# A change to a kernel

A Trainium2 kernel in raw Bass. Each change is traced through the code before it is run; then its result is given, and at the end why.

## The inputs

From the reference program:

~~~python
D_MODEL = 2048
BATCH = 1
SEQ = 512
DEPTH = 1
HEAD_DIM = 64
N_Q_HEADS = 16
N_KV_HEADS = 4
Q_PER_KV = N_Q_HEADS // N_KV_HEADS
ATTN_WIDTH = N_Q_HEADS * HEAD_DIM
KV_WIDTH = N_KV_HEADS * HEAD_DIM
WINDOW = 128
BLOCK = 128
ROPE_THETA = 500000.0
ROT_DIM = HEAD_DIM // 4
CONV_WIDTH = D_MODEL // 2
CONV_K = 3
N_MEM = 256
X_HEADS = 4
X_HEAD_DIM = 128
X_WIDTH = X_HEADS * X_HEAD_DIM
D_FF = -(-8 * D_MODEL // (3 * 256)) * 256
IN_SIZES = (ATTN_WIDTH, KV_WIDTH, KV_WIDTH, CONV_WIDTH, CONV_WIDTH, CONV_WIDTH, D_MODEL, D_MODEL)
IN_WIDTH = sum(IN_SIZES)
EPS = 1e-6
kernel_name = "hybrid_swa_sink_shortconv_gated_merge"
_drawn_inputs = setup_inputs
def setup_inputs(seed: int = 0) -> dict:
    key = jax.random.key(seed)
    ks = jax.random.split(key, 20)
    f32 = jnp.float32
    def nrm(k, shape, scale):
        return jax.random.normal(k, shape, f32) * scale
    L, D = DEPTH, D_MODEL
    return {
        "x": nrm(ks[0], (BATCH, SEQ, D), 1.0),
        "mem": nrm(ks[1], (BATCH, N_MEM, D), 1.0),
        "g_mix": 1.0 + nrm(ks[2], (L, D), 0.02),
        "w_in": nrm(ks[3], (L, D, IN_WIDTH), D ** -0.5),
        "conv_w": nrm(ks[4], (L, CONV_K, CONV_WIDTH), CONV_K ** -0.5),
        "sinks": nrm(ks[5], (L, N_Q_HEADS), 0.5),
        "w_attn_o": nrm(ks[6], (L, ATTN_WIDTH, D), ATTN_WIDTH ** -0.5),
        "w_conv_o": nrm(ks[7], (L, CONV_WIDTH, D), CONV_WIDTH ** -0.5),
        "w_out": nrm(ks[8], (L, D, D), D ** -0.5),
        "g_xattn": 1.0 + nrm(ks[9], (L, D), 0.02),
        "g_mem": 1.0 + nrm(ks[10], (L, D), 0.02),
        "w_xq": nrm(ks[11], (L, D, X_WIDTH), D ** -0.5),
        "w_xkv": nrm(ks[12], (L, D, 2 * X_WIDTH), D ** -0.5),
        "w_xo": nrm(ks[13], (L, X_WIDTH, D), X_WIDTH ** -0.5),
        "g_ffn": 1.0 + nrm(ks[14], (L, D), 0.02),
        "w_gate_up": nrm(ks[15], (L, D, 2 * D_FF), D ** -0.5),
        "w_down": nrm(ks[16], (L, D_FF, D), D_FF ** -0.5),
        "g_final": 1.0 + nrm(ks[17], (D,), 0.02),
    }
def setup_inputs(seed=0):
    import zlib
    import numpy as np
    out = dict(_drawn_inputs(seed))
    spreads = {}
    factors = {'g_mix': 2.914,
     'sinks': 64.0,
     'g_xattn': 8.0,
     'g_mem': 8.0,
     'g_ffn': 14.119,
     'g_final': 7.987}
    for name, (base, spread) in spreads.items():
        noise = np.random.default_rng([zlib.crc32(name.encode()), seed]).standard_normal(out[name].shape)
        drawn = base * np.exp(spread * noise) if base else spread * noise
        out[name] = __import__('jax').numpy.asarray(drawn.astype(out[name].dtype))
    for name, factor in factors.items():
        out[name] = (out[name] * factor).astype(out[name].dtype)
    return out
~~~

## The kernel

This version passes the check below. Parts that the changes do not touch are left out, as marked.

~~~python
from contextlib import ExitStack
from dataclasses import dataclass
import numpy as np
import concourse.bass as bass
from concourse import mybir
F32 = mybir.dt.float32
F32R = mybir.dt.float32r
ACT = mybir.ActivationFunctionType
ALU = mybir.AluOpType
P = 128
D = 2048
SEQ = 512
NMEM = 256
KT = D // P
TT = SEQ // P
MT = NMEM // P
HD = 64
# ... lines 18 to 24 left out
CT = CONV // P
TAPS = 3
XH = 4
XHD = 128
FF = -(-8 * D // (3 * 256)) * 256
HT = FF // P
CK = 4
SK = 16
DB = 8
EPS = 1e-6
NEG = -3.0e38
# ... lines 36 to 52 left out
B_DOWN = B_U0 + KT
# ... lines 54 to 63 left out
G_DOWN = G_U0 + 1
G_LAST = G_DOWN + 8
RAW = 4
SPL = 4
KP = KT // 2
TH = SEQ // 2
BLOCKS = HT - 4
# ... lines 71 to 73 left out
def x_units(k):
    first = [(3 * max(b - 1, 0) + 1) // 2 for b in (k, k + 1)]
# ... lines 76 to 87 left out
class Stage:
# ... lines 89 to 118 left out
    def number(self, name, b):
        return 14 * self.base + product_counts(self.blocks)[0][name, b]
    def halves(self):
        return 14 * (self.base + self.blocks)
# ... lines 123 to 128 left out
def build(nc, x, mem, g_mix, w_in, conv_w, sinks, w_attn_o, w_conv_o, w_out, g_xattn, g_mem,
          w_xq, w_xkv, w_xo, g_ffn, w_gate_up, w_down, g_final, rope, out):
    with ExitStack() as ctx:
        def sem(name):
            return ctx.enter_context(nc.semaphore(name))
        KB = 1024
        base = -(-nc.sbuf_base // 32) * 32
        size = 200 * KB + 7552
        ctx.enter_context(nc.sbuf_tensor("arena", [P, size + base - nc.sbuf_base], mybir.dt.uint8))
        def at(name, off, shape, dt=F32):
            return nc.alloc_sbuf_tensor_at(name, shape, dt, offset=base + off)
        h_both = at("h_both", 0, [P, 2, KT, SEQ], F32R)
        h_hi, h_lo = h_both[:, 0, :, :], h_both[:, 1, :, :]
        raw = at("raw", 64 * KB, [P, RAW, 2, 512])
        w_hi = at("w_hi", 80 * KB, [P, SPL, 512], F32R)
        w_lo = at("w_lo", 88 * KB, [P, SPL, 512], F32R)
# ... lines 145 to 177 left out
        m_f_ = [at(f"m{n}_f", o_ * KB, [P, KP, 2, TH])[:, :, 1, :] for n, o_ in ((1, 160), (2, 176))]
        u_pair = at("u_pair", 0, [P, KT, 2, 2, TH], F32R)
        s_res = at("s_res", 128 * KB, [P, 16, 2, SEQ], F32R)
        braw = [at(f"braw{i}", (64, 96)[i] * KB, [P, 4, KP, P]) for i in range(2)]
        gate_t = at("gate_t", 112 * KB, [P, 2, 2, SEQ])
        up_t = at("up_t", 120 * KB, [P, 2, 2, SEQ])
# ... lines 184 to 190 stand in the diff
        snap_c = at("snap_c", 194 * KB, [P, 2, TH])
        ybuf = at("ybuf", 196 * KB, [P, 2, SEQ])
        o = 200 * KB
        rbc = at("rbc", o, [P, SEQ]); o += 2 * KB
        pt_hi = at("pt_hi", o, [P, 2, 2, P], F32R); ssq = at("ssq", o, [P, SEQ]); o += 2 * KB
        mask = at("mask", o, [P, 256]); o += KB
        ident = at("ident", o, [P, P]); o += 512
# ... lines 198 to 203 left out
        rcol = at("rcol", o + 32, [P, TT])
        rtm = at("rtm", o + 64, [P, TT])
# ... lines 206 to 208 left out
        rtp = at("rtp", o + 192, [P, TT])
# ... lines 210 to 216 left out
        snap_a = ssq[:, :].rearrange("p (a n) -> p a n", a=2)
# ... lines 218 to 220 left out
        w_slots = [[w[:, i, :].rearrange("p (k n) -> p k n", k=4) for i in range(4)] for w in (w_hi, w_lo)]
# ... lines 222 to 226 left out
        def operand(st, name, kp):
            if name in ("P1", "P2", "P4"):
                kt, t2 = 2 * kp + (name != "P1"), int(name == "P4")
                if st is mix:
                    return u_pair[:, kt, t2, :, :].rearrange("p a n -> p (a n)"), u_pair[:, kt, t2, 0, :]
                return h_both[:, t2, kt, :], h_both[:, t2, kt, 0:TH]
            both = st.sums[{"Q5": 0, "P6": 1, "P7": 2, "P3": 3}[name]]
            return both[:, kp, :, :].rearrange("p a n -> p (a n)"), both[:, kp, 0, :]
        def weights(name, b):
            return braw[b % 2][:, {"P1": 0, "Q5": 0, "P6": 0, "P4": 0, "P7": 1, "P2": 2, "P3": 3}[name], :, :]
        def merged_place(k):
            return mrg_t[:, (k + KP) % KT, :, :]
        def act_place(i):
# ... lines 240 to 245 stand in the diff
        acc_dram = nc.dram_tensor("residual_spilled", [4, P, 4, SEQ], F32, kind="Internal").ap()
        x_dram = nc.dram_tensor("x_spilled", [P, KT, SEQ], F32, kind="Internal").ap()
        y_dram = nc.dram_tensor("branches_spilled", [KT, P, 2, SEQ], F32, kind="Internal").ap()
        mrg_dram = nc.dram_tensor("merged_spilled", [KT, P, SEQ], F32, kind="Internal").ap()
        bank = [ctx.enter_context(nc.psum_tensor(f"bank{i}", [P, 512], F32)) for i in range(8)]
        A, B = bank[0:4], bank[4:8]
        def banks(g):
            if g < G_OPROJ:
                return B if g >= G_CONV or g == 1 else A
            return B if (g - G_OPROJ) % 2 else A
        X_FIRST = {0: (4,), 1: (5,), 2: (6,), 3: (7,)}
        X_STEPS = {7: (8, 9), 8: (10, 11), 11: (12, 13), 12: (14, 15)}
        def x_bank(m):
            return bank[m] if m < 8 else B[m % 4]
        def x_before(m):
            return m - 3
        def regions(X, Y):
            return [[bk[:, :].rearrange("p (a n) -> p a n", a=2) for bk in pair]
                    for pair in ((X[0], X[3]), (X[1], Y[0]), (X[2], Y[1]))]
# ... lines 265 to 271 left out
        s_raw = [sem(f"raw_loaded{i}") for i in range(RAW)]
        s_hi = sem("weights_hi_ready")
        s_lo = sem("weights_lo_ready")
        s_used = sem("weights_used")
        s_done = sem("bank_done")
        s_freed = sem("bank_freed")
# ... lines 278 to 283 left out
        s_rcol = sem("x_rstd_ready")
# ... lines 285 to 310 left out
        s_sqr = sem("squares_ready")
# ... lines 312 to 336 left out
        s_ald = [sem(f"residual_reloaded{c}") for c in range(4)]
# ... lines 338 to 347 left out
        ffn = Stage(KT, BLOCKS, 0, ffn_snap, G_U0, B_DOWN, 0, *regions(B, A), s_both,
                    *ffn_slots, *block_sems)
        down = [Stage(KT + BLOCKS + DB * i, DB, 0, ffn_snap, G_DOWN + 4 * i + 3, B_DOWN + 4 * CK * (i + 1), 4 + 12 * i, *regions(B, A),
# ... lines 351 to 353 left out
        def quad_forms(i, n):
# ... lines 355 to 359 left out
            both = down[i].sums[m]
            return d_sum4 if n == 6 else d_sums[i][m], both[:, :, 0, :], both[:, :, 1, :]
        s_qld = s_x
# ... lines 363 to 365 left out
        s_add = [sem(f"residual_added{i}") for i in range(2)]
# ... lines 367 to 377 left out
        s_gy = sem("attention_then_conv_branch_gated")
        s_msp = [sem(f"merged_spilled{i}") for i in range(2)]
        s_mld = [sem(f"merged_loaded{n}") for n in range(7)]
        s_upp = sem("hidden_ready")
        s_ahi = sem("hidden_hi_ready")
# ... lines 383 to 390 stand in the diff
        s_v = sem("vector_step")
        block = ctx.enter_context(nc.Block())
        @block.sync
        def _(sp):
            sp.dma_start(x_nat[:, 0, :], x[0, 0:P, :]).then_inc(s_x[0], 16)
# ... lines 396 to 402 left out
            def load(n0, per, i, c, w, row, col):
                n = n0 + c
                free = 2 * (n - RAW) + 2
                if i is None:
                    if n >= RAW:
                        sp.wait_ge(s_lo, free)
                    src = w[row:row + 256, col:col + 512].rearrange("(b p) n -> p b n", p=P)
                    sp.dma_start(raw[:, n % RAW, :, :], src).then_inc(s_raw[n % RAW], 16)
                else:
                    need = sp.to_reg(i * (2 * per) + free)
                    src = w[bass.ds(row, 256), bass.ds(col, 512)].rearrange("(b p) n -> p b n", p=P)
                    sp.dma_start(raw[:, n % RAW, :, :], src).wait_op(s_lo, need, "sem-ge").then_inc(s_raw[n % RAW], 16)
# ... lines 415 to 433 left out
            def gate_load(b, q):
                if b == 0:
                    sp.wait_ge(s_lo, B_OPROJ + 7 * CT + 2 * q + 2)
                elif b == 1:
                    sp.wait_ge(s_mslo, 14)
                else:
                    sp.wait_ge(mix.lo, mix.number(("P7", "P4", "P3")[0 if q == 1 else 2 if q == 3 else 1], b - 2) + 2)
                col = (GA0, GC0)[q % 2] + b * P
                sp.dma_start(braw[b % 2][:, q, :, :], gates[q // 2][:, :, col:col + P]).then_inc(mix.raw[b % 2][q], 16)
# ... lines 443 to 447 left out
            def merged_load(n):
                k = range(4 * n, 4 * n + 4) if n < 3 else range(n + 9, n + 10)
                if n < 3:
                    sp.wait_ge(mix.used, mix.number(("Q5", "P6", "P7")[n], KT - 1) + 2)
                else:
                    sp.wait_ge(mix.used, mix.halves())
                for t in k[-2:]:
                    sp.wait_ge(s_msp[t % 2], 16 * (t // 2 + 1))
                first = (k[0] + KP) % KT
# ... lines 457 to 473 left out
            wgu, wd = w_gate_up[0], w_down[0]
# ... lines 475 to 478 left out
            halves = wgu.rearrange("(k e p) n -> e p k n", e=2, p=P)
            def block_load(b, q):
                if b == 0:
                    sp.wait_ge(s_lo, B_U0 + 8 + 2 * q + 2)
# ... lines 483 to 487 left out
                else:
                    sp.wait_ge(ffn.lo, ffn.number(("P7", "P4", "P3")[0 if q == 1 else 2 if q == 3 else 1], b - 2) + 2)
                col = (4 + b) * P + FF * (q % 2)
                sp.dma_start(braw[b % 2][:, q, :, :], halves[q // 2][:, :, col:col + P]).then_inc(ffn.raw[b % 2][q], 16)
# ... lines 492 to 496 left out
            def act_load(i):
                st = (ffn, *down)[i // CK]
                sp.wait_ge(ffn.used, st.number("Q5", st.blocks - 1) + 2)
# ... lines 500 to 503 left out
                sp.dma_start(act_place(i)[:, 1, :].bitcast(F32), hid_dram[act_tile(i)]).then_inc(s_hld[i % CK], 16)
            def quad_load(i, n):
                st = (ffn, *down)[i]
                h0, e, t2 = (CK + SK) * i + CK, n % 2, n // 2
                sp.wait_ge(ffn.used, st.number(("P1", "P2", "P6", "P4")[n], st.blocks - 1) + 2)
                for p in range(2):
                    sp.wait_ge(s_hsp[p], 16 * ((h0 + SK) // 2))
                dst = raw_21 if n == 2 else quad_forms(i, (0, 2, None, 5)[n])[0]
                src = hid_dram[h0:h0 + SK].rearrange("(k e) p (t n) -> e t p k n", e=2, t=2)[e, t2]
                sp.dma_start(dst, src).then_inc(s_qld[n], 16)
            def down_load(i, p):
                row, col = (CK + SK) * i * P + 256 * (p % 2), 512 * (p // 2)
                src = wd[row:row + 256, col:col + 512].rearrange("(b p) n -> p b n", p=P)
                n = (B_DOWN + 4 * CK * i) // 2 + p
                if p < RAW:
                    st = (ffn, *down)[i]
                    sp.wait_ge(ffn.lo, st.number("P7" if p == 1 else "P3" if p == 3 else "P4", st.blocks - 2) + 2)
                else:
                    sp.wait_ge(s_lo, 2 * (n - RAW) + 2)
                sp.dma_start(raw[:, n % RAW, :, :], src).then_inc(s_raw[n % RAW], 16)
            def down_block_load(i, b, q):
                st, before = down[i], (ffn, *down)[i]
                if b == 0:
                    sp.wait_ge(s_lo, B_DOWN + 4 * CK * i + 8 + 2 * q + 2)
                else:
                    last, n = (before, before.blocks - 1) if b == 1 else (st, b - 2)
                    sp.wait_ge(ffn.lo, last.number(("P7", "P4", "P3")[0 if q == 1 else 2 if q == 3 else 1], n) + 2)
# ... lines 531 to 554 stand in the diff
                for p in range(RAW, 8):
                    down_load(i, p)
                for q in range(4):
                    down_block_load(i, 0, q)
# ... lines 559 to 569 stand in the diff
            pool.memset(mask[:, :], 0.0).then_inc(s_const0, 1)
            pool.memset(ones[:, :], 1.0).then_inc(s_const, 1)
            pool.wait_ge(s_const0, 2)
            pool.affine_select(out=ident[:, :], in_=ident[:, :], compare_op=ALU.not_equal, fill=1.0,
                               base=0, pattern=[[-1, P]], channel_multiplier=1).then_inc(s_const, 1)
            pool.affine_select(out=mask[:, :], in_=mask[:, :], compare_op=ALU.is_gt, fill=NEG,
# ... lines 576 to 582 left out
            def branch_spill(n):
                kind, c = divmod(n, 4)
                pool.wait_ge(s_freed, 4 * (G_OPROJ + n) + 4)
                pool.dma_start(y_dram[4 * c:4 * c + 4].rearrange("j p a n -> p j a n")[:, :, kind, :],
                               tile4[:, :, :]).then_inc(s_ysp[n % 2], 16)
# ... lines 588 to 594 left out
            for i in range(2):
                pool.wait_ge(s_freed, 4 * (G_OPROJ + 7) + 2 * i + 2)
                pool.dma_start(y_dram[12 + 2 * i:14 + 2 * i].rearrange("j p a n -> p j a n")[:, :, 1, :],
                               tile4[:, 2 * i:2 * i + 2, :]).then_inc(s_ysp[i], 16)
# ... lines 599 to 607 left out
            pool.wait_ge(mix.used, mix.halves())
# ... lines 609 to 611 left out
            for c in range(4):
                pool.wait_ge(s_hs, 4 * c + 4)
                pool.dma_start(acc_dram[c], acc[:, 4 * c:4 * c + 4, :]).then_inc(s_asp[c], 16)
# ... lines 615 to 617 left out
            def group_added(u, c):
                pool.wait_ge(s_freed, 4 * (G_DOWN + (u // 12) * 4 + c) + 4)
                for g, t in enumerate((gate_t, up_t)):
                    pool.dma_start(acc_dram[c][:, 2 * g:2 * g + 2, :], t[:, u % 2, :, :], accum_op=ALU.add).then_inc(s_add[u % 2], 16)
            def block_added(st, b):
                pool.wait_ge(st.gf, st.base + b + 1)
                pool.dma_start(acc_dram[b // 2][:, 2 * (b % 2), :], gate_t[:, b % 2, 0, :], accum_op=ALU.add).then_inc(s_add[b % 2], 16)
                pool.wait_ge(st.uf, st.base + b + 1)
                pool.dma_start(acc_dram[b // 2][:, 2 * (b % 2) + 1, :], up_t[:, b % 2, 0, :], accum_op=ALU.add).then_inc(s_add[b % 2], 16)
# ... lines 627 to 633 left out
            pool.wait_ge(ffn.used, down[1].halves())
            pool.dma_start(gfin[:, :], g_final.partition_broadcast(P)).then_inc(s_gfin, 16)
        @block.tensor
        def _(pe):
            def wait_block(b0, per, i, k):
                pe.wait_ge(s_lo, b0 + k + 1 + (i * per if i is not None else 0))
            def columns(bk, k, n, hi, lo, width=SEQ, wait_bank=None, first=0):
                s = (first + k) % SPL
                for j in range(4):
# ... lines 643 to 648 left out
                    mm = pe.matmul(o_, w_lo[:, s, c], hi, start=False, stop=(k == n - 1))
# ... lines 650 to 653 left out
            def rows(bk, k, n, hi, lo, tiles, inc, wait_bank=None):
                s = k % SPL
                for j in tiles:
# ... lines 657 to 661 left out
                    mm = pe.matmul(bk[j][:, :], lo[:, c], w_hi[:, s, :], start=False, stop=(k == n - 1))
# ... lines 663 to 668 left out
            def square_sums(bk, n):
                pe.wait_ge(s_sqa, n)
                for t in range(TT):
                    mm = pe.matmul(bk[:, t:t + 1], ssq[:, t * P:(t + 1) * P], ones[:, 0:1], start=True, stop=True)
                mm.then_inc(s_sum, 1)
            def broadcast_rstd(bk, n):
                pe.wait_ge(s_rcol, n)
                for t in range(TT):
                    mm = pe.matmul(bk[:, t * P:(t + 1) * P], rcol[:, t:t + 1].to_broadcast([P, P]), ident[:, :],
# ... lines 678 to 680 left out
            def x_in(m):
                t, kg = divmod(m, 4)
# ... lines 683 to 686 left out
                for q in range(4):
                    k = 4 * kg + q
                    mm = pe.transpose(x_bank(m)[:, q * P:(q + 1) * P], x_nat[:, t, k * P:(k + 1) * P], ident[:, :])
# ... lines 690 to 697 left out
            def qkv_transposes(g, t):
                pe.wait_ge(s_stage, 4 * g + t + 1)
                src = stage[:, t, :, :].rearrange("p h d -> p (h d)") if g < 2 else kdup[:, t, :, :, :].rearrange("p h a d -> p (h a d)")
                for q in range(4):
                    mm = pe.transpose(banks(g)[t][:, q * P:(q + 1) * P], src[:, q * P:(q + 1) * P], ident[:, :])
# ... lines 703 to 727 left out
            def scores(u):
# ... lines 729 to 733 left out
                for e in range(2):
                    q, ks = slice(n * P, (n + 1) * P), slice((n - 1) * P + c0, (n + 1) * P)
                    pe.matmul((S0, S1)[e][:, c0:256], q_s[:, p, e, q], k_hi[:, p // 2, ks], start=True, stop=False)
                    mm = pe.matmul((S0, S1)[e][:, c0:256], q_s[:, p, e, q], k_lo[:, p // 2, ks], start=False, stop=True)
# ... lines 738 to 792 left out
            def product(st, name, b):
# ... lines 794 to 849 left out
                def wide():
                    for half in range(2):
# ... lines 852 to 854 left out
                        for q in range(4):
                            both, _ = operand(st, name, 4 * half + q)
                            mm = pe.matmul(r, st.slot_hi[st.slot(n + half)][:, q, :], both, start=(not on and half == 0 and q == 0),
# ... lines 858 to 860 left out
                def narrow():
                    for half in range(2):
                        pe.wait_ge(st.lo, n + half + 1)
                        for q in range(4):
                            _, u_h = operand(st, name, 4 * half + q)
                            mm = pe.matmul(r[:, 1, :], st.slot_lo[st.slot(n + half)][:, q, :], u_h, start=False,
# ... lines 867 to 876 left out
            def products(st):
                product(st, "P1", 0)
                product(st, "Q5", 0)
                for b in range(st.blocks):
                    for name, n in cycle_products(b, st.blocks):
                        product(st, name, n)
            def blocks_freed(st, c):
                end = st.base + st.blocks
                def f(j):
                    if c == 0:
                        pe.wait_ge((st.g2, st.u1, st.g1, st.g2)[j], end if j == 3 else end - 1)
                    elif j < 2:
                        pe.wait_ge((st.u1, st.g1)[j], end)
                    else:
                        pe.wait_ge(s_freed, 4 * st.last_group + j + 1)
                return f
            products(mix)
            for c in range(4):
                for k in range(KT):
# ... lines 896 to 898 left out
                    src = merged_place(k)
                    columns(banks(G_WOUT + c), k, KT, src[:, 0, :], src[:, 1, :], wait_bank=blocks_freed(mix, c) if c < 2 else freed(G_WOUT + c))
            for k in range(KT):
# ... lines 902 to 908 left out
                if 10 <= k < 14:
                    for m in range(2 * (k - 10), 2 * (k - 10) + 2):
                        kg, t = divmod(m, MT)
# ... lines 912 to 915 left out
                        for q in range(4):
                            mm = pe.transpose(B[1 + m % 3][:, q * P:(q + 1) * P],
                                              mem_n[:, t, (4 * kg + q) * P:(4 * kg + q + 1) * P], ident[:, :])
                        mm.then_inc(s_mT, 1)
# ... lines 920 to 936 left out
            def x_transposes(h):
                for c in range(MT):
# ... lines 939 to 942 left out
                    for t in range(TT):
                        pe.wait_ge(s_xp, TT * h + t + 1)
                        mm = pe.transpose(A[2 + c][:, t * P:(t + 1) * P], px[:, TT * h + t, c * P:(c + 1) * P], ident[:, :])
                    mm.then_inc(s_xpT, 1)
            for k in range(KT):
                wait_block(B_XV, 0, None, k)
                rows(banks(G_XV), k, KT, mem_t[:, k, 0, :], mem_t[:, k, 1, :], range(MT), 2, wait_bank=freed(G_XV))
# ... lines 950 to 954 left out
            for h in range(XH):
# ... lines 956 to 958 left out
                for c in range(MT):
                    mm = pe.matmul(B[h][:, :], vx[:, c, h * XHD:(h + 1) * XHD], pt_x[:, h, c, :],
                                   start=(c == 0), stop=(c == MT - 1))
                mm.then_inc(s_xoo, 1)
            for c in range(4):
                for k in range(XH):
# ... lines 965 to 971 left out
                    columns(banks(G_XO + c), k, XH, xo_t[:, k, 0, :], xo_t[:, k, 1, :], wait_bank=wb)
            def hidden(g, b, per_g, per_b, i, norm=False):
                for k in range(KT):
# ... lines 975 to 977 left out
                    columns(banks(g), k, KT, h_hi[:, k, :], h_lo[:, k, :], wait_bank=freed(g, per_g, i))
                    if norm and k == 12:
                        square_sums(A[0], 2 * KT)
                    if norm and k == 14:
                        broadcast_rstd(A[0], 3)
            hidden(G_G0, B_G0, 0, 0, None, norm=True)
# ... lines 984 to 990 stand in the diff
                    for k in range(CK):
                        wait_block(B_DOWN + CK * (4 * i + c), 0, None, k)
                        if c == 0:
# ... lines 994 to 1015 stand in the diff
                n = (b0 + k) // 2
                s = (b0 + k) % SPL
                if k % 2 == 0:
                    act.wait_ge(s_raw[n % RAW], 16 * (n // RAW + 1) + (i * (2 * per) if i is not None else 0))
                if k == SPL - 1 and g:
                    act.wait_ge(s_done, 4 * g + (i * (4 * gper) if i is not None else 0))
                elif b0 + k >= SPL:
                    before = g if k >= SPL else g - 1
                    act.wait_ge(s_used, b0 + k - SPL + 1 - before + (i * (per - gper) if i is not None else 0))
                sc = 1.0 if gain is None else gain[:, k:k + 1]
                nc.scalar.activation(w_hi[:, s, :], raw[:, n % RAW, (b0 + k) % 2, :], ACT.Copy, scale=sc).then_inc(s_hi, 1)
            def group(b0, g, n, gain=None, per=0, gper=0, i=None, after=None):
                for k in range(n):
                    hi(b0, g, k, gain, per, gper, i)
# ... lines 1030 to 1034 left out
            def x_hi(m):
                t, kg = divmod(m, 4)
                act.wait_ge(s_xT, m + 1)
                nc.scalar.activation(h_hi[:, 4 * kg:4 * kg + 4, t * P:(t + 1) * P],
                                     x_bank(m)[:, :].rearrange("p (k q) -> p k q", k=4), ACT.Copy).then_inc(s_xhi, 1)
            for m in range(4):
                x_hi(m)
                if m == 1:
                    act.wait_ge(s_parT, 1)
                    nc.scalar.activation(par[:, :], bank[7][:, 0:88], ACT.Copy).then_inc(s_par, 1)
                    act.wait_ge(s_par, 1)
            def root(n, dst, var):
                act.wait_ge(s_var, n)
                nc.scalar.activation(dst, var, ACT.Sqrt).then_inc(s_root, 1)
            def qk_hi(g, t):
                act.wait_ge(s_tr, 4 * g + t + 1)
                src, ts = banks(g)[t][:, :].rearrange("p (k q) -> p k q", k=4), slice(t * P, (t + 1) * P)
# ... lines 1052 to 1060 left out
            for g in range(4):
                for k in range(KT):
# ... lines 1063 to 1066 left out
                    if (g, k) in SQUARES:
# ... lines 1068 to 1070 left out
                        nc.scalar.activation(x_sq[:, :], x_nat[:, t, :], ACT.Square, accum_out=ssx[:, t:t + 1]).then_inc(s_ssx, 1)
# ... lines 1072 to 1075 left out
            def exps(u):
# ... lines 1077 to 1079 left out
                for e in range(2):
                    nc.scalar.activation(probs[:, r, e, c0:256], probs[:, r, e, c0:256], ACT.Exp, bias=s[:, 1, e:e + 1],
                                         accum_out=s[:, 2, e:e + 1])
# ... lines 1083 to 1100 left out
            for g in range(6):
                for k in range(KT):
# ... lines 1103 to 1108 left out
                    if g % 3 == 2 and k in (3, 6, 9, 12):
                        j, ct = k // 3 - 1, 4 * (g // 3) + k // 3 - 1
                        act.wait_ge(s_freed, 4 * (G_CONV + g - 1) + j + 1)
                        nc.scalar.activation(tile4[:, j, :], v_c[:, j, :], ACT.Copy,
                                             scale=par[:, 4 * KT + 2 * CT + ct:4 * KT + 2 * CT + ct + 1]).then_inc(s_tap, 1)
# ... lines 1114 to 1128 left out
                def f(j):
                    act.wait_ge(s_freed, 4 * g + j + 1 + (i * (4 * gper) if i is not None else 0))
                    nc.scalar.activation(tile4[:, j, :], tile4[:, j, :], func).then_inc(s_gate, 1)
# ... lines 1132 to 1290 left out
            def square(t, src, dst):
                if t % KT >= 4:
                    act.wait_ge(s_sqa, t - 3)
                nc.scalar.activation(dst, src, ACT.Square).then_inc(s_sqr, 1)
# ... lines 1295 to 1339 left out
            def x_exp(u):
                act.wait_ge(s_xm, u + 1)
                nc.scalar.activation(px[:, u, :], B[u % 4][:, 0:NMEM], ACT.Exp, bias=st_x[:, 1, u:u + 1],
                                     scale=XHD ** -0.5, accum_out=st_x[:, 2, u:u + 1]).then_inc(s_xe, 1)
# ... lines 1344 to 1394 left out
            def form_hi(i, n):
# ... lines 1396 to 1401 left out
                src, hi_, _ = quad_forms(i, n)
# ... lines 1403 to 1412 left out
            def classic_part(i, n):
                hi(B_DOWN + CK * (4 * i + n // CK), G_DOWN + 4 * i + n // CK, n % CK)
                if i < 2 and n in FORMS:
                    form_hi(i, FORMS[n])
                if i < 2 and n % CK == CK - 1 and n >= 2 * CK - 1:
                    for j in range(4):
                        group_out(i, n // CK - 1, j)
# ... lines 1420 to 1468 left out
            for k in range(SPL):
                if k == 2:
                    gate_second(ffn, BLOCKS - 1)
                act.wait_ge(ffn.used, ffn.halves() - SLOTS + k + 1)
# ... lines 1473 to 1477 left out
            for i, st in enumerate(down):
# ... lines 1479 to 1482 left out
                for b in range(DB - 1):
                    for name, n in cycle_products(b, DB):
# ... lines 1485 to 1489 left out
                        if name == "P6" and b == 0:
                            form_hi(i, 6)
                        if name == "P6" and b and n == b:
                            gate_second(st, b - 1)
                        if name == "P7":
# ... lines 1495 to 1498 left out
                block_hi(st, "P7", DB - 1)
                gate_second(st, DB - 2)
                block_hi(st, "P2", DB - 1)
                copy_p1_p6(st, DB - 1)
                block_hi(st, "P4", DB - 1)
                block_hi(st, "P3", DB - 1)
                copy_p1_p6_p7(st, DB - 1)
                for k in range(SPL):
                    if k == 2:
                        gate_second(st, DB - 1)
                    act.wait_ge(st.used, st.halves() - SLOTS + k + 1)
                    classic_part(i + 1, k)
                    hidden_hi(CK * (i + 1) + k)
# ... lines 1512 to 1532 stand in the diff
            def link(ins):
                ins.then_inc(s_v, 1)
                step[0] += 1
                dve.wait_ge(s_v, step[0])
            def rsqrt(n, dst, var, tmp, total):
                nc.vector.tensor_scalar(var, total, 1.0 / D, EPS, ALU.mult, ALU.add).then_inc(s_var, 1)
                dve.wait_ge(s_root, n)
                link(nc.vector.reciprocal(dst, dst))
                link(nc.vector.tensor_tensor(tmp, dst, dst, ALU.mult))
                link(nc.vector.tensor_tensor(tmp, tmp, var, ALU.mult))
                link(nc.vector.tensor_scalar(tmp, tmp, -0.5, 1.5, ALU.mult, ALU.add))
                return nc.vector.tensor_tensor(dst, dst, tmp, ALU.mult)
            def lo(b0, per, i, k, g=None):
                n = (b0 + k) // 2
                s = (b0 + k) % SPL
                dve.wait_ge(s_hi, b0 + k + 1 + (i * per if i is not None else 0))
                src = raw[:, n % RAW, (b0 + k) % 2, :]
                if g is None:
                    nc.vector.tensor_tensor(w_lo[:, s, :], src, w_hi[:, s, :], ALU.subtract).then_inc(s_lo, 1)
                else:
                    nc.vector.scalar_tensor_tensor(w_lo[:, s, :], src, g[:, k:k + 1], w_hi[:, s, :],
                                                   ALU.mult, ALU.subtract).then_inc(s_lo, 1)
            def group(b0, n, g=None, per=0, i=None, after=None):
                for k in range(n):
                    lo(b0, per, i, k, g)
# ... lines 1558 to 1562 left out
            def out_of(g, j, per=0, i=None):
                dve.wait_ge(s_freed, 4 * g + j + 1 + (i * per if i is not None else 0))
            def done(g, j, per=0, i=None):
                dve.wait_ge(s_done, 4 * g + j + 1 + (i * per if i is not None else 0))
            def x_lo(m):
                t, kg = divmod(m, 4)
                dve.wait_ge(s_xhi, m + 1)
                sl = (slice(None), slice(4 * kg, 4 * kg + 4), slice(t * P, (t + 1) * P))
                nc.vector.tensor_tensor(h_lo[sl], x_bank(m)[:, :].rearrange("p (k q) -> p k q", k=4), h_hi[sl],
                                        ALU.subtract).then_inc(s_xlo, 1)
# ... lines 1573 to 1585 left out
            def qkv_out(g, t):
                if g:
                    done(G_QKV + g + 1, t)
                else:
                    dve.wait_ge(s_done, 4 * G_QKV + 2 * t + 2)
# ... lines 1591 to 1593 left out
                nc.vector.tensor_scalar(stage[:, t, :, :].rearrange("p h d -> p (h d)"), ps[:, :], rcol[:, t:t + 1],
                                        None, ALU.mult).then_inc(s_freed, 1 if g else 2)
# ... lines 1596 to 1620 left out
            def qk_lo(g, t):
                dve.wait_ge(s_qhi, 4 * g + t + 1)
                src, ts = banks(g)[t][:, :].rearrange("p (k q) -> p k q", k=4), slice(t * P, (t + 1) * P)
                if g < 2:
                    for e in range(2):
                        r, other = slice(HD * e, HD * e + HD), slice(HD * (1 - e), HD * (1 - e) + HD)
                        last = nc.vector.tensor_tensor(q_s[other, 4 * g:4 * g + 4, e, ts], src[r],
                                                       q_s[r, 4 * g:4 * g + 4, e, ts], ALU.subtract)
                else:
                    nc.vector.tensor_tensor(k_lo[:, :, ts], src, k_hi[:, :, ts], ALU.subtract)
                    last = nc.vector.tensor_tensor(v_both[:, t, :, 1, :], stage[:, t, NKV:2 * NKV, :], v_both[:, t, :, 0, :],
# ... lines 1632 to 1640 left out
            def masked(u):
# ... lines 1642 to 1646 left out
                for e in range(2):
                    ins = nc.vector.tensor_tensor_reduce(out=probs[:, u % 3, e, c0:256], in0=A[e][:, c0:256], in1=mask[:, c0:256],
                                                         scale=HD ** -0.5, scalar=NEG, op0=ALU.add, op1=ALU.max,
                                                         accum_out=s[:, 0, e:e + 1])
# ... lines 1651 to 1666 left out
            def heads_sum(u):
# ... lines 1668 to 1670 left out
                for e in range(2):
                    q = slice(e * P, (e + 1) * P)
                    ins = nc.vector.tensor_tensor(o_sum[HD * e:HD * e + HD, u % 2, :], A[3][0:HD, q], o_low[0:HD, q], ALU.add)
# ... lines 1674 to 1737 left out
                def f(j):
                    done(g, j, per, i)
                    if g == G_G0:
                        dve.wait_ge(s_rbc, 3)
                    nc.vector.tensor_tensor(tile4[:, j, :], banks(g)[j][:, :], rbc[:, :], ALU.mult).then_inc(s_freed, 1)
# ... lines 1743 to 1957 left out
            def add_square(t, sq):
                dve.wait_ge(s_sqr, t + 1)
                if t % KT == 0:
                    nc.vector.tensor_copy(ssq[:, :], sq).then_inc(s_sqa, 1)
                else:
                    dve.wait_ge(s_sqa, t)
                    nc.vector.tensor_tensor(ssq[:, :], ssq[:, :], sq, ALU.add).then_inc(s_sqa, 1)
# ... lines 1965 to 1982 left out
            def rstd(n, bk):
                dve.wait_ge(s_sum, n)
                rsqrt(n + 2, rcol[:, :], rtm[:, :], rtp[:, :], bk[:, 0:TT]).then_inc(s_rcol, 1)
                dve.wait_ge(s_rcol, n + 1)
# ... lines 1987 to 2194 left out
            def form_lo(i, n):
                dve.wait_ge(s_dhi, 7 * i + {0: 1, 1: 2, 2: 3, 3: 4, 4: 5, 5: 6, 6: 7}[n])
                src, hi_, lo_ = quad_forms(i, n)
                nc.vector.tensor_tensor(lo_, src, hi_, ALU.subtract).then_inc(s_dlo, 1)
            FORMS = {8: 0, 9: 1, 10: 2, 11: 3, 13: 4, 14: 5}
            def classic_part(i, n):
                lo(B_DOWN + CK * (4 * i + n // CK), 0, None, n % CK)
                if i < 2 and n in (5, 6):
                    quad_sums(i, n - 5)
                if i < 2 and n in FORMS:
                    form_lo(i, FORMS[n])
# ... lines 2206 to 2216 left out
            for i, st in enumerate(down):
# ... lines 2218 to 2221 left out
                for b in range(DB - 1):
                    for name, n in cycle_products(b, DB):
# ... lines 2224 to 2242 left out
                        if name == "P7":
# ... lines 2244 to 2248 left out
                block_lo(st, "P7", DB - 1)
                block_lo(st, "P2", DB - 1)
                gate_joined(st, DB - 2)
                block_lo(st, "P4", DB - 1)
                up_first(st, DB - 2)
                block_lo(st, "P3", DB - 1)
                up_joined(st, DB - 2)
                up_second(st, DB - 1)
                gate_first(st, DB - 1)
                for k in range(SPL):
                    classic_part(i + 1, k)
                    hidden_lo(CK * (i + 1) + k)
                gate_joined(st, DB - 1)
                up_first(st, DB - 1)
                up_joined(st, DB - 1)
# ... lines 2264 to 2305 stand in the diff
    import concourse.bacc as bacc
    from concourse.bass_utils import run_bass_kernel_spmd
    nc = bacc.Bacc("TRN2", target_bir_lowering=False, num_devices=1)
    arrays, args = {}, []
    for name in _INS:
# ... lines 2311 to 2315 left out
    args.append(nc.dram_tensor("out_0_dram", (1, SEQ, D), F32, kind="ExternalOutput").ap())
# ... lines 2317 to 2319 left out
~~~

## The check

Each version is built for the chip and then run in the instruction-level simulator with its race detector on. The run must end, and the outputs must be finite and agree with the reference within bounds. A version can fail by a data race, a semaphore race, a deadlock, NaN or inf, wrong values, a read of memory that it has not written, or a refusal by the build. The simulator fills memory that was never written with NaN and refuses most reads of bytes that still belong to an earlier tile.

## Change 1, to the kernel above

~~~diff
--- before.py
+++ after.py
@@ -184,7 +184,10 @@
         acc_end = at("acc_end", 144 * KB, [P, KT, SEQ])
         raw_21 = at("raw_21", 144 * KB, [P, KP, 2, TH])[:, :, 0, :]
         gfin = at("gfin", 176 * KB, [P, D])
-        y_out = at("y_out", 0, [P, TT, D])
+        y_out = at("y_out", 96 * KB, [P, TT, D])
+        end_raw = at("end_raw", 0, [P, RAW, 2, 512])
+        end_hi = at("end_hi", 16 * KB, [P, 3 * CK, 512], F32R)
+        end_lo = at("end_lo", 40 * KB, [P, 3 * CK, 512], F32R)
         tile4 = at("tile4", 192 * KB, [P, 4, SEQ])
         pt_x = at("pt_x", 96 * KB, [P, XH, MT, SEQ])
         snap_b = at("snap_b", 192 * KB, [P, 2, TH])
@@ -240,6 +243,20 @@
             return s_res[:, (0, 12, 0)[i // CK] + i % CK, :, :]
         def act_tile(i):
             return (CK + SK) * (i // CK) + i % CK
+        END = [(t, c) for c in range(4) for t in range(3)] + [(3, c) for c in range(4)]
+        def end_weight(c, k):
+            if c == 0:
+                return w_hi[:, k % SPL, :], w_lo[:, k % SPL, :]
+            return end_hi[:, CK * (c - 1) + k, :], end_lo[:, CK * (c - 1) + k, :]
+        def end_source(n):
+            p = n // 2
+            return raw[:, p, n % 2, :] if p < RAW else end_raw[:, p - RAW, n % 2, :]
+        def end_bank(i):
+            first, second = banks(G_LAST), banks(G_LAST + 1)
+            return (first[0], first[1], first[2], second[2], first[3], second[0], second[3], second[1])[i % 8]
+        def y_part(i):
+            t, c = END[i]
+            return y_out[:, t, 512 * c:512 * c + 512]
         def evicted(n, j):
             return (gate_t, up_t)[j // 2][:, n % 2, j % 2, :]
         hid_dram = nc.dram_tensor("hidden_spilled", [HT, P, SEQ], F32, kind="Internal").ap()
@@ -383,8 +400,8 @@
         s_alo = sem("hidden_lo_ready")
         s_hsp = [sem(f"hidden_spilled{i}") for i in range(2)]
         s_hld = [sem(f"hidden_loaded{i}") for i in range(CK)]
-        s_fT = sem("final_transposed")
-        s_y = sem("y_ready")
+        s_y = sem("y_ready_by_vector")
+        s_ys = sem("y_ready_by_scalar")
         s_out = sem("out_stored")
         s_var = sem("variance_ready")
         s_root = sem("root_ready")
@@ -531,24 +548,28 @@
                 row, col = ((CK + SK) * i + CK) * P, 2 * P * b + P * (q % 2)
                 src = wd[row:row + SK * P].rearrange("(k e p) n -> e p k n", e=2, p=P)
                 sp.dma_start(braw[b % 2][:, q, :, :], src[q // 2][:, :, col:col + P]).then_inc(ffn.raw[b % 2][q], 16)
+            def residual_load(c):
+                for p in range(2):
+                    sp.wait_ge(s_add[p], 32 * (9 + c))
+                sp.wait_ge(ffn.used, down[1].number("P6" if c < 2 else "P7", DB - 1) + 2)
+                sp.dma_start(acc_end[:, 4 * c:4 * c + 4, :], acc_dram[c]).then_inc(s_ald[c], 16)
+            def end_load(p):
+                row, col = (CK + SK) * 2 * P + 256 * (p % 2), 512 * (p // 2)
+                src = wd[row:row + 256, col:col + 512].rearrange("(b p) n -> p b n", p=P)
+                sp.wait_ge(ffn.used, down[1].number("P2", DB - 1) + 2)
+                sp.dma_start(end_raw[:, p - RAW, :, :], src).then_inc(s_qld[p - RAW], 16)
             for i in range(3):
                 for p in range(RAW):
                     down_load(i, p)
                 for k in range(CK):
                     act_load(CK * i + k)
                 if i == 2:
-                    for c in range(2):
-                        for p in range(2):
-                            sp.wait_ge(s_add[p], 32 * (9 + c))
-                        sp.wait_ge(ffn.used, down[1].number("P6", DB - 1) + 2)
-                        sp.dma_start(acc_end[:, 4 * c:4 * c + 4, :], acc_dram[c]).then_inc(s_ald[c], 16)
+                    residual_load(0)
+                    residual_load(1)
                     for p in range(RAW, 8):
-                        down_load(i, p)
-                    for c in range(2, 4):
-                        for p in range(2):
-                            sp.wait_ge(s_add[p], 32 * (9 + c))
-                        sp.wait_ge(ffn.used, down[1].number("P7", DB - 1) + 2)
-                        sp.dma_start(acc_end[:, 4 * c:4 * c + 4, :], acc_dram[c]).then_inc(s_ald[c], 16)
+                        end_load(p)
+                    residual_load(2)
+                    residual_load(3)
                     continue
                 for n in (0, 2, 1, 3):
                     quad_load(i, n)
@@ -559,11 +580,18 @@
                 for b in range(1, DB):
                     for q in (1, 0, 2, 3):
                         down_block_load(i, b, q)
-            for m in range(2 * TT):
-                t, f = m // 2, slice((m % 2) * (D // 2), (m % 2 + 1) * (D // 2))
-                sp.wait_ge(s_y, 2 * (m + 1))
-                sp.dma_start(out[0, t * P:(t + 1) * P, f], y_out[:, t, f]).then_inc(s_out, 16)
-            sp.wait_ge(s_out, 16 * 2 * TT)
+            for t in range(TT - 1):
+                sp.wait_ge(s_ys, 2 * t + 2)
+                sp.wait_ge(s_y, 2 * t + 2)
+                sp.dma_start(out[0, t * P:(t + 1) * P, :], y_out[:, t, :]).then_inc(s_out, 16)
+            for c in (2, 0, 3, 1):
+                f = slice(512 * c, 512 * c + 512)
+                if c < 2:
+                    sp.wait_ge(s_ys, 7 + c)
+                else:
+                    sp.wait_ge(s_y, 5 + c)
+                sp.dma_start(out[0, 3 * P:4 * P, f], y_out[:, 3, f]).then_inc(s_out, 16)
+            sp.wait_ge(s_out, 16 * 7)
         @block.gpsimd
         def _(pool):
             pool.memset(ident[:, :], 0.0).then_inc(s_const0, 1)
@@ -984,7 +1012,7 @@
             pe.wait_ge(s_rbc, 3)
             hidden(G_U0, B_U0, 0, 0, None)
             products(ffn)
-            for i in range(3):
+            for i in range(2):
                 for c in range(4):
                     g = G_DOWN + 4 * i + c
                     free = blocks_freed((ffn, *down)[i], c) if c < 2 else freed(g)
@@ -994,22 +1022,35 @@
                             pe.wait_ge(s_alo, CK * i + k + 1)
                         act = act_place(CK * i + k)
                         columns(banks(g), k, CK, act[:, 0, :], act[:, 1, :], wait_bank=free)
-                if i < 2:
-                    products(down[i])
-            FB = banks(G_LAST)
-            square_sums(FB[0], 3 * KT)
-            for m in range(TT * 4):
-                t, kg = divmod(m, 4)
-                bk = bank[(m + 1) % 8] if FB is A else bank[(m + 5) % 8]
-                if m >= 7:
-                    pe.wait_ge(s_y, m - 7 if m > 7 else 1)
-                if m == 7:
-                    pe.wait_ge(s_rcol, 4)
-                if m >= 8:
-                    pe.wait_ge(s_y, m - 7)
+                products(down[i])
+            first, second = blocks_freed(down[1], 0), blocks_freed(down[1], 1)
+            def end_rows(i):
+                t, c = END[i]
+                if i < 8:
+                    (first, first, first, second, first, second, second, second)[i]((0, 1, 2, 2, 3, 0, 3, 1)[i])
+                else:
+                    pe.wait_ge(s_freed, 4 * G_LAST + i - 7)
+                    pe.wait_ge(s_sqr, 2 * KT + i - 7)
+                if t == 0:
+                    pe.wait_ge(s_ald[c], 16)
                 for q in range(4):
-                    mm = pe.transpose(bk[:, q * P:(q + 1) * P], acc_end[:, 4 * kg + q, t * P:(t + 1) * P], ident[:, :])
-                mm.then_inc(s_fT, 1)
+                    pe.matmul(end_bank(i)[:, q * P:(q + 1) * P], acc_end[:, 4 * c + q, t * P:(t + 1) * P], ident[:, :],
+                              start=(q == 0), stop=False, is_transpose=True)
+            def end_products(i):
+                t, c = END[i]
+                ts = slice(t * P, (t + 1) * P)
+                for k in range(CK):
+                    wait_block(B_DOWN + CK * (8 + c), 0, None, k)
+                    if i == 0:
+                        pe.wait_ge(s_alo, 2 * CK + k + 1)
+                    act, (hi, lo) = act_place(2 * CK + k), end_weight(c, k)
+                    pe.matmul(end_bank(i)[:, :], act[:, 0, ts], hi, start=False, stop=False)
+                    pe.matmul(end_bank(i)[:, :], act[:, 0, ts], lo, start=False, stop=False)
+                    mm = pe.matmul(end_bank(i)[:, :], act[:, 1, ts], hi, start=False, stop=(k == CK - 1))
+                mm.then_inc(s_done, 1)
+            for i in range(16):
+                end_rows(i)
+                end_products(i)
         @block.scalar
         def _(act):
             def hi(b0, g, k, gain=None, per=0, gper=0, i=None):
@@ -1512,21 +1553,41 @@
                 if i == 0:
                     for n in range(SPL, 4 * CK):
                         classic_part(1, n)
-            def f_sq(c):
-                def f(j):
-                    act.wait_ge(s_freed, 4 * (G_LAST + c) + j + 1)
-                    square(2 * KT + 4 * c + j, acc_end[:, 4 * c + j, :], tile4[:, j, :])
-                return f
             for n in range(SPL, 4 * CK):
-                classic_part(2, n)
-                if n >= 2 * CK:
-                    f_sq(n // CK - 2)(n % CK)
-            for j in range(4):
-                f_sq(2)(j)
+                m = B_DOWN + 2 * 4 * CK + n
+                if n == SPL:
+                    act.wait_ge(ffn.used, down[1].halves())
+                if n % 2 == 0 and n < 2 * RAW:
+                    act.wait_ge(s_raw[m // 2 % RAW], 16 * (m // 2 // RAW + 1))
+                elif n % 2 == 0:
+                    act.wait_ge(s_qld[n // 2 - RAW], 16 * 4)
+                nc.scalar.activation(end_hi[:, n - SPL, :], end_source(n), ACT.Copy).then_inc(s_hi, 1)
             nc.scalar.activation(rtm2[:, :], rmem[:, :], ACT.Sqrt)
-            for j in range(4):
-                f_sq(3)(j)
-            root(5, rcol[:, :], rtm[:, :])
+            def rows_square(i):
+                t, c = END[i]
+                act.wait_ge(s_done, 4 * G_LAST + i + 1)
+                if i >= 2:
+                    act.wait_ge(s_sqr, 2 * KT + i - 1)
+                nc.scalar.activation(tile4[:, i % 2, :], end_bank(i)[:, :], ACT.Square,
+                                     accum_out=ssq[:, 4 * t + c:4 * t + c + 1]).then_inc(s_sqr, 1)
+            def rows_scale(t):
+                for c in range(2):
+                    y = y_out[:, t, 512 * c:512 * c + 512]
+                    nc.scalar.activation(y, y, ACT.Copy, scale=rcol[:, t:t + 1]).then_inc(s_ys, 1)
+            for i in range(12):
+                rows_square(i)
+            root(5, rcol[:, 0:3], rtm[:, 0:3])
+            act.wait_ge(s_rcol, 4)
+            rows_scale(0)
+            rows_square(12)
+            rows_scale(1)
+            rows_square(13)
+            rows_scale(2)
+            rows_square(14)
+            rows_square(15)
+            root(6, rcol[:, 3:4], rtm[:, 3:4])
+            act.wait_ge(s_rcol, 5)
+            rows_scale(3)
         @block.vector
         def _(dve):
             step = [0]
@@ -2264,42 +2325,41 @@
                 if i == 0:
                     for n in range(SPL, 4 * CK):
                         classic_part(1, n)
-            def last_sum(t):
-                g, j = G_LAST + t // 4, t % 4
-                done(g, j)
-                if j == 0:
-                    dve.wait_ge(s_ald[t // 4], 16)
-                nc.vector.tensor_tensor(acc_end[:, t, :], acc_end[:, t, :], banks(g)[j][:, :], ALU.add).then_inc(s_freed, 1)
-            def last_square(t):
-                add_square(2 * KT + t, tile4[:, t % 4, :])
             for n in range(SPL, 4 * CK):
-                classic_part(2, n)
-                if n >= 2 * CK:
-                    last_sum(n - 2 * CK)
-                if n >= 2 * CK + 2:
-                    last_square(n - 2 * CK - 2)
-            for t in range(8, 12):
-                last_sum(t)
-                last_square(t - 2)
-            last_square(10)
-            last_square(11)
-            last_sum(12)
-            last_sum(13)
-            for t in range(14, KT):
-                last_sum(t)
-                last_square(t - 2)
-            last_square(KT - 2)
-            last_square(KT - 1)
-            FB = banks(G_LAST)
-            rstd(3, FB[0])
+                dve.wait_ge(s_hi, B_DOWN + 2 * 4 * CK + n + 1)
+                nc.vector.tensor_tensor(end_lo[:, n - SPL, :], end_source(n), end_hi[:, n - SPL, :], ALU.subtract).then_inc(s_lo, 1)
+            def rows_gain(i):
+                done(G_LAST + i // 4, i % 4)
+                c = END[i][1]
+                nc.vector.tensor_tensor(y_part(i), end_bank(i)[:, :], gfin[:, 512 * c:512 * c + 512], ALU.mult).then_inc(s_freed, 1)
+            def rows_rstd(n, t0, nt):
+                dve.wait_ge(s_sqr, 2 * KT + 4 * (t0 + nt))
+                tiles = slice(t0, t0 + nt)
+                squares = ssq[:, 4 * t0:4 * (t0 + nt)].rearrange("p (t c) -> p t c", c=4)
+                link(nc.vector.tensor_reduce(rtp[:, tiles], squares, mybir.AxisListType.X, ALU.add))
+                rsqrt(n, rcol[:, tiles], rtm[:, tiles], rtp[:, tiles], rtp[:, tiles]).then_inc(s_rcol, 1)
+            def rows_scale(t):
+                dve.wait_ge(s_rcol, 4 + t // 3)
+                for c in range(2, 4):
+                    y = y_out[:, t, 512 * c:512 * c + 512]
+                    dve.wait_ge(s_freed, 4 * G_LAST + END.index((t, c)) + 1)
+                    nc.vector.tensor_scalar(y, y, rcol[:, t:t + 1], None, ALU.mult).then_inc(s_y, 1)
             dve.wait_ge(s_gfin, 16)
-            for m in range(TT * 4):
-                t, kg = divmod(m, 4)
-                bk = bank[(m + 1) % 8] if FB is A else bank[(m + 5) % 8]
-                dve.wait_ge(s_fT, m + 1)
-                f = slice(512 * kg, 512 * kg + 512)
-                nc.vector.scalar_tensor_tensor(y_out[:, t, f], bk[:, :], rcol[:, t:t + 1], gfin[:, f],
-                                               ALU.mult, ALU.mult).then_inc(s_y, 1)
+            for i in range(12):
+                if i == 2:
+                    for p in range(2):
+                        dve.wait_ge(s_add[p], 32 * 12)
+                rows_gain(i)
+            rows_rstd(5, 0, 3)
+            rows_scale(0)
+            rows_gain(12)
+            rows_scale(1)
+            rows_gain(13)
+            rows_scale(2)
+            rows_gain(14)
+            rows_gain(15)
+            rows_rstd(6, 3, 1)
+            rows_scale(3)
 _INS = ["x", "mem", "g_mix", "w_in", "conv_w", "sinks", "w_attn_o", "w_conv_o", "w_out", "g_xattn", "g_mem",
         "w_xq", "w_xkv", "w_xo", "g_ffn", "w_gate_up", "w_down", "g_final"]
 def kernel(**inputs):
~~~

### Trace

1. The diff, in order.
- Arena: `y_out` moves from 0 to 96 KB; `end_raw` (0–16 KB), `end_hi` (16–40) and `end_lo` (40–64) are new.
- Helpers: `END`, `end_weight`, `end_source`, `end_bank`, `y_part`.
- Semaphores: `s_fT` goes; `s_ys` joins `s_y`.
- Sync: `residual_load`, `end_load` on `s_qld`; seven stores.
- PE: the third down group becomes token-major, with the residual transposed into the same bank.
- ACT: `end_hi` splits, `rows_square` into `tile4[:, i % 2]` and `ssq`, `rows_scale`.
- DVE: `end_lo` splits, `rows_gain`, `rows_rstd`, `rows_scale`.

2. Can `end_load` overwrite live operands? `end_raw` covers `h_both[:, 0, 0:8]`, the operands of P1 (even) and P2 (odd). It waits for `ffn.used` at P2 of block 7, plus 2; the cumulative count also covers the earlier P1. `end_hi` reaches P4's half, and ACT first waits `down[1].halves()`. `end_lo` follows through `s_hi`. Closed.

3. Do the load counts agree? `s_qld = s_x`: one printed load on `s_x[0]`, two `quad_load` calls (i = 0, 1) and one `end_load` give 64 = `16 * 4`. The other initial loads are left out; the old forms rest on the same base. For n = 8, 10, 12, 14 the index is 0, 1, 2, 3. For n = 4..7 `end_source` reads `raw[:, 2..3]` and waits `s_raw[m // 2 % RAW]`; the slots agree if `B_DOWN` is a multiple of 8.

4. Weights: `wait_block(B_DOWN + CK * (8 + c), ..., k)` asks `s_lo >= B_DOWN + 32 + 4c + k + 1`, which is the increment for n = 4c + k. For c = 0 the slots `w_hi[:, 0..3]` are never rewritten, because n >= 4 goes to `end_hi`. Closed.

5. Does the transpose seed accumulate properly? `start=(q == 0)` clears the bank's bits; q = 1..3 find them clear and overwrite. The Trainium skill on PSUM says that an fp32 transpose sets the bits, so the products add. Result: `act.T @ w` of [128 tokens, 512], plus the residual of the same tokens and columns. The values are right.

6. Banks: i = 0..7 map to first[0], first[1], first[2], second[2], first[3], second[0], second[3], second[1]. The wait list uses the same functions with j = 0, 1, 2, 2, 3, 0, 3, 1. For i = 8 the waits are `s_freed >= 4 * G_LAST + 1` and `s_sqr >= 2 * KT + 1`, so both readers of i = 0 have finished; for i = 15 they are +8 and +8. No deadlock here.

7. `y_out` over 96–128 KB: t = 0, 1 lie on `braw[1]`, t = 2 on `gate_t`, t = 3 on `up_t`. `rows_gain(0)` and `(1)` follow DVE's own last `block_lo`, which followed ACT's. i = 2 first waits `s_add[p] >= 32 * 12`: 24 units, 12 per parity, 32 each. Every Pool read of the two buffers has finished.

8. Tail counts: `rows_rstd(5, 0, 3)` waits 2KT + 12, exactly i = 0..11; `rows_rstd(6, 3, 1)` waits 2KT + 16. `s_rcol` goes 4, then 5; `s_var` 5, then 6. Stores: `s_ys` 2, 4, 6, then 7, 8; `s_y` 2, 4, 6, then 7, 8; 7 stores make 112. Closed.

9. Are ACT and DVE kept apart on the result bank? `rows_square(i)` waits `s_done >= 4 * G_LAST + i + 1` and reads `end_bank(i)`. `rows_gain(i)` waits on the same value and reads the same bank. At i = 4 ACT also waits `s_sqr >= 2 * KT + 3`, which only ACT raises, and DVE waits on nothing from ACT. Both read all 128 partitions and all 512 columns of one bank, and nothing orders them. The Trainium skill on PSUM counts ScalarE read with VectorE read on one bank and quadrant as a collision, and says to guard by bank. The printed pairs of this kind (`x_hi`/`x_lo`, `qk_hi`/`qk_lo`) put a semaphore between the engines. This stays open, and recurs for i = 0..15.

10. Are the scratch buffers of `rows_square` free? `tile4[:, 0]` is 192–194 KB, the bytes of `snap_b`; `tile4[:, 1]` is 194–196, those of `snap_c`; `ssq` is `snap_a`. The old `f_sq` waited for `s_freed` from `last_sum`, which DVE issued after its last `up_joined`. That wait went with the block. `rows_square(0)` now waits only for `s_done` of product 0. On PE that product needs `s_lo` for n = 0..3, `s_alo` to 2CK + 4, `g2` at end - 1 and the first residual chunk. DVE raises the first two inside the `range(SPL)` loop, ahead of `gate_joined(st, DB - 1)`, `up_first(st, DB - 1)` and `up_joined(st, DB - 1)`. ACT's twelve `end_hi` steps wait on `ffn.used` and loads, none on those three.

11. Product 1 asks `u1` at end - 1 and product 2 `g1` at end - 1; neither covers the three calls. Product 3 has c = 1 and needs `s_lo` for n = 4..7, which DVE raises after `up_joined`. So squares 0, 1 and 2 may write the snapshot bytes with no order against the last joins. Which snapshot each join reads is left out, so this is a strong possibility only. In time the twelve ACT splits make an actual overwrite unlikely; a detector that goes by ordering would still report it.

12. Operands: `tensor_reduce` over [P, 3, 4] in SBUF, `Copy` with a per-partition scale, and a matmul into one bank are all legal. `s_ald[c]` is waited at t = 0, and PE's order covers later t.

13. Weighing: arithmetic, counts, bounds and progress hold. What remains is unordered access between ACT and DVE: both reading one PSUM bank after one increment, on every trip, and the lost order on the snapshot bytes. The first would be met at i = 0, though a detector might not count two reads, and the second rests on left-out lines. The forecast is a race report, with a pass quite possible.

Verdict before the run: it fails with a data race (chance of passing: 43 in 100).

### Result

The version failed with a data race.

~~~text
PsumBankConflict: PSUM bank conflict (core 0): DVE READ(bank4) and the earlier Activation READ(bank4) both use PSUM bank 4, partitions 0-31, and nothing orders them: the earlier instruction is Activation instruction #2354 and engine DVE is only synchronized with Activation instructions through #2352.
Prior Instruction I-24675 : ACT Activation wait:S[bank_done]>=157 out=[dt.float32@tile4_110_set:[[2048, 128], [1, 512]], dt.float32@ssq_117_set:[[512, 128], [1, 1]]] in=[dt.float32@bank4_set:[[512, 128], [1, 512]], 0, 1, 0] func=ActivationFunctionType.Square  update:S[squares_ready]++1
Current Instruction I-31853 : DVE TensorTensor wait:S[bank_done]>=157 out=[dt.float32@y_out_106_set:[[8192, 128], [1, 512]]] in=[dt.float32@bank4_set:[[512, 128], [1, 512]], dt.float32@gfin_105_set:[[2048, 128], [1, 512]]] op=AluOpType.mult  update:S[bank_freed]++1
~~~

## Trying a fix

Step 9: Activation #2354 is `rows_square(0)` and the DVE read is `rows_gain(0)`; both wait only for `s_done` 157 on bank 4. Letting ACT follow `s_freed` orders every pair and also restores steps 10 and 11's lost order, because DVE issues the gains after its last joins.

~~~diff
--- before.py
+++ after.py
@@ -1567,4 +1567,5 @@
                 t, c = END[i]
                 act.wait_ge(s_done, 4 * G_LAST + i + 1)
+                act.wait_ge(s_freed, 4 * G_LAST + i + 1)
                 if i >= 2:
                     act.wait_ge(s_sqr, 2 * KT + i - 1)
~~~

Each square now follows the gain that reads its bank, and `rows_square(0)` follows the last joins on the snapshot bytes. No cycle appears: gains 0 to 11 wait for no square beyond what PE already needed for bank reuse, and gains 12 to 15 follow in the same order on both engines. The remaining risk is a fault hidden until now, such as the accumulation onto the transposes or a reused buffer whose readers are left out. Chance of passing: 77 in 100.

The patched version passed the check.

The run confirms that the one added wait clears the report, and that the seeded accumulation and the wait counts pass the check; it was not run on a chip. The patch cures the fault and keeps the change whole. It gives up the overlap of each square with the gain on the same bank, which the bank rule forbids, and also the chance for a square to run before that gain; `rows_square(i)` may still run beside `rows_gain(i + 1)`, except at i = 11, where `rows_rstd(5, 0, 3)` waits for the square first. The `s_done` wait kept above it is now implied.

## Why change 1 failed

Two reads count as a conflict when two engines make them on one PSUM bank and 32-partition quadrant with no order between them. The message applies that rule, and the Trainium skill's PSUM page gives it. Before the change, only DVE read the result banks; `f_sq` squared `acc_end` in SBUF, after `s_freed`.

On a chip. That page measured ScalarE-read with VectorE-read raising `PSUM_COLLISION`, with mostly wrong data in colliding reads, so this version would be harmed where the two reads overlap. It was not run on a chip.

The trace in hindsight. Step 9 decided it, and the message confirms it at i = 0. Step 13's reservation that "a detector might not count two reads" is settled: it does count them.

Steps 10 and 11 named a second possible fault, squares 0 to 2 over the snapshot bytes. The patched version orders those squares after the last joins as well, so its run does not show whether that fault alone would have been reported; the bodies of the joins are left out. Step 3 rested on left-out loads of `s_x` and on `B_DOWN` being a multiple of 8; the patched version keeps those lines and passes.

To carry over. When a change gives a PSUM result two readers on ScalarE and VectorE, check that their reads of one bank and quadrant are ordered, directly or through other waits, and do not merely follow the same matmul increment, since two such reads collide when they overlap.
